# A change to a kernel

A Trainium2 kernel in Tile for eight cores. Each change is traced through the code before it is run; then its result is given, and at the end why.

## The inputs

From the reference program:

~~~python
D_MODEL = 1024
BATCH = 1
SEQ = 512
DEPTH = 2
CHUNK = 64
Q_BLOCK = 128
EPS = 1e-6
ML_HEADS = 4
ML_HD = 256
ML_W = ML_HEADS * ML_HD
ML_CONV = 4
GLA_HEADS = 4
GLA_DK = 64
GLA_DV = 128
GLA_WK = GLA_HEADS * GLA_DK
GLA_W = GLA_HEADS * GLA_DV
GLA_RANK = 16
GLA_TAU = 16.0
DSA_HEADS = 4
DSA_HD = 128
DSA_W = DSA_HEADS * DSA_HD
IDX_HEADS = 8
IDX_DIM = 64
TOPK_MAX = 256
REL_BUCKETS = 32
REL_MAX_DIST = 128
D_MIX = ML_W + GLA_W + DSA_W
COLUMN_LAYOUT = (
    ('ml_q', ML_W), ('ml_k', ML_W), ('ml_v', ML_W), ('ml_o', ML_W), ('ml_z', ML_W),
    ('ml_i', ML_HEADS), ('ml_f', ML_HEADS),
    ('gla_q', GLA_WK), ('gla_k', GLA_WK), ('gla_v', GLA_W), ('gla_a', GLA_RANK), ('gla_r', GLA_W),
    ('dsa_q', DSA_W), ('dsa_k', DSA_W), ('dsa_v', DSA_W), ('dsa_z', DSA_W),
    ('idx_q', IDX_HEADS * IDX_DIM), ('idx_k', IDX_DIM), ('idx_w', IDX_HEADS),
)
N_IN = sum(width for _, width in COLUMN_LAYOUT)
kernel_name = 'hybrid_mlstm_gla_dsa_block'
def setup_float32(seed: int = 0) -> dict:
    key = jax.random.key(0)
    ks = jax.random.split(key, 16)
    f32 = jnp.float32
    def nrm(k, shape, scale):
        return jax.random.normal(k, shape, f32) * scale
    x = nrm(ks[0], (BATCH, SEQ, D_MODEL), 1.0)
    norm_g = 1.0 + nrm(ks[1], (DEPTH, D_MODEL), 0.02)
    w_in = nrm(ks[2], (DEPTH, D_MODEL, N_IN), D_MODEL ** -0.5)
    ml_conv_w = nrm(ks[3], (DEPTH, ML_CONV, 2 * ML_W), ML_CONV ** -0.5)
    ml_conv_b = nrm(ks[4], (DEPTH, 2 * ML_W), 0.02)
    ml_b_i = nrm(ks[5], (DEPTH, ML_HEADS), 0.1)
    ml_b_f = jnp.linspace(3.0, 6.0, ML_HEADS, dtype=f32)[None, :] + nrm(ks[6], (DEPTH, ML_HEADS), 0.1)
    ml_norm_g = 1.0 + nrm(ks[7], (DEPTH, ML_W), 0.02)
    gla_w_a = nrm(ks[8], (DEPTH, GLA_RANK, GLA_WK), GLA_RANK ** -0.5)
    gla_b_a = nrm(ks[9], (DEPTH, GLA_WK), 0.02)
    gla_norm_g = 1.0 + nrm(ks[10], (DEPTH, GLA_W), 0.02)
    dsa_q_g = 1.0 + nrm(ks[11], (DEPTH, DSA_HD), 0.02)
    dsa_k_g = 1.0 + nrm(ks[12], (DEPTH, DSA_HD), 0.02)
    w_out = nrm(ks[13], (DEPTH, D_MIX, D_MODEL), D_MIX ** -0.5)
    rel_bias = nrm(ks[14], (REL_BUCKETS, DSA_HEADS), 0.2)
    return {'x': x, 'norm_g': norm_g, 'w_in': w_in, 'ml_conv_w': ml_conv_w, 'ml_conv_b': ml_conv_b,
            'ml_b_i': ml_b_i, 'ml_b_f': ml_b_f, 'ml_norm_g': ml_norm_g, 'gla_w_a': gla_w_a,
            'gla_b_a': gla_b_a, 'gla_norm_g': gla_norm_g, 'dsa_q_g': dsa_q_g, 'dsa_k_g': dsa_k_g,
            'w_out': w_out, 'rel_bias': rel_bias}
def setup_float32(seed=0):
    import zlib
    import numpy as np
    out = dict(_drawn_inputs(seed))
    spreads = {}
    factors = {'ml_conv_b': 7.647,
     'ml_b_i': 64.0,
     'ml_norm_g': 4.67,
     'gla_b_a': 8.0,
     'gla_norm_g': 7.009,
     'dsa_q_g': 8.0,
     'dsa_k_g': 8.0,
     'rel_bias': 19.316}
    for name, (base, spread) in spreads.items():
        noise = np.random.default_rng([zlib.crc32(name.encode()), seed]).standard_normal(out[name].shape)
        drawn = base * np.exp(spread * noise) if base else spread * noise
        out[name] = jnp.asarray(drawn.astype(out[name].dtype))
    for name, factor in factors.items():
        out[name] = (out[name] * factor).astype(out[name].dtype)
    return out
def setup_inputs():
    return {k: jnp.asarray(v).astype(jnp.bfloat16) for k, v in setup_float32(0).items()}
~~~

## The kernel

This version passes the check below. Parts that the changes do not touch are left out, as marked.

~~~python
import math
import numpy as np
import ml_dtypes
from concourse import mybir, bass
ACT = mybir.ActivationFunctionType
ALU = mybir.AluOpType
AX = mybir.AxisListType
bf = mybir.dt.bfloat16
f32 = mybir.dt.float32
EPS = 1e-6
G8 = [list(range(8))]
OFF = {}
_o = 0
for _n, _w in (
    ("ml_q", 1024), ("ml_k", 1024), ("ml_v", 1024), ("ml_o", 1024), ("ml_z", 1024), ("ml_i", 4), ("ml_f", 4),
    ("gla_q", 256), ("gla_k", 256), ("gla_v", 512), ("gla_a", 16), ("gla_r", 512),
    ("dsa_q", 512), ("dsa_k", 512), ("dsa_v", 512), ("dsa_z", 512), ("idx_q", 512), ("idx_k", 64), ("idx_w", 8),
):
    OFF[_n] = _o
    _o += _w
ML = dict(q=0, k=256, v=512, o=768, z=1024, i=1280, f=1281, dk=1282, dv=1410)
GD = dict(iq=0, ik=512, iw=576, gq=584, gk=648, gv=712, gr=840, ga=968, dq=984, dz=1496)
WCOLS = 2008
NR = 8
NEG = -1e30
BIGN = -1e18
def input_shard_spec():
    return {}
# ... lines 29 to 53 left out
def kernel(tc, ins, outs):
    nc = tc.nc
    V, S, P, T, SY = nc.vector, nc.scalar, nc.gpsimd, nc.tensor, nc.sync
# ... lines 57 to 65 left out
    c_trd = nc.inline_tensor(np.concatenate([tri - mid, mid, 1.0 - mid, np.ones((128, 1), np.float32)], 1).astype(np.float32), name="c_trd")
# ... lines 67 to 73 left out
    c_io = nc.inline_tensor(np.concatenate([np.tile(np.arange(8.0), (128, 1)), np.where(r < 64, -1 / 16, 1 / 16)[:, None], np.where(r < 64, np.log(0.125), 0.0)[:, None]], 1).astype(np.float32), name="c_io")
    with tc.sbuf_pool(name="sb", bufs=1) as sp, tc.psum_pool(name="ps", bufs=1) as pp, tc.tile_pool(name="dr", bufs=1, space=bass.MemoryType.DRAM) as dp:
        def mm(shape=(128, 512)):
            return pp.tile(list(shape), f32, name="mm", tag="mm", bufs=4)
        def tp(shape=(128, 512)):
            return pp.tile(list(shape), bf, name="tp", tag="tp", bufs=2)
        def ac(shape=(128, 512)):
            return pp.tile(list(shape), f32, name="ac", tag="ac", bufs=2)
        def tpf(shape=(128, 512)):
            return pp.tile(list(shape), f32, name="tpf", tag="tp", bufs=2)
        pools = [sp]
        def st(shape, dt=f32, name=None, **kw):
            return pools[-1].tile(list(shape), dt, name=name, **kw)
        keep = st
        def perm(shape, dt=f32, name=None, **kw):
            return sp.tile(list(shape), dt, name=name, **kw)
        def local(fn, nm, *a):
            with tc.sbuf_pool(name=nm, bufs=1, reuse_waits="tile") as q:
                pools.append(q)
                fn(*a)
                pools.pop()
        xs = st([128, 4, 1024], bf, "xs", tag="big")
        xv = ins["x"][0].rearrange("(n p) d -> p n d", p=128)
        idb = st([128, 128], bf, "idb")
        S.dma_start(out=idb[:], in_=c_idb[:, :])
# ... lines 99 to 111 left out
        S.dma_start(out=g0[:], in_=ins["norm_g"][0].rearrange("(k p) -> p k", p=128))
        S.dma_start(out=ohs[:], in_=c_oh[:, bass.ds(384 - hd * 128, 640)])
        S.dma_start(out=rbs[:], in_=ins["rel_bias"][:, :])
# ... lines 115 to 118 left out
        trd = st([128, 131], f32, "trd")
        aT = st([17, 512], bf, "aT")
# ... lines 121 to 129 left out
        mhalf = st([128, 4], f32, "mhalf")
        P.memset(mhalf[:], -0.5)
        W = [st([128, 8, WCOLS], bf, f"W{l}") for l in range(2)]
# ... lines 133 to 137 left out
        scr = dp.tile([128 * 2560], bf, name="scr")
        g0f = st([128, 8], f32, "g0f")
        def warm_pe(k, ps=None):
            if ps is None:
                ps = mm()
            for _ in range(k):
                T.matmul(ps[:], lhsT=wz[:, 0:128], rhs=wz[:], start=True, stop=True)
        def rsq(out, in_, n):
            P.tensor_scalar(out, in_, 1.0 / n, EPS, ALU.mult, ALU.add)
            P.tensor_tensor(out=out, in0=out, in1=mhalf[: out.shape[0], : out.shape[1]], op=ALU.pow)
        rs = st([128, 4], f32, "rs")
# ... lines 149 to 152 left out
        PE = mybir.EngineType.PE
        POOL = mybir.EngineType.Pool
        def rs_vec():
            V.tensor_scalar(hrs[:], rs[:], 0.5, None, ALU.mult)
            V.tensor_tensor(rs2[:], rs[:], rs[:], ALU.mult)
            V.tensor_scalar(rsh[:], rs2[:], 0.5, None, ALU.mult)
        def rs_small(l):
            if l == 1:
                V.tensor_reduce(ss[:], rxx_[1][:, :, :].rearrange("p r (a t) -> p t r a", a=2), AX.XY, ALU.add)
                rsq(rs[:], ss[:], 1024.0)
                rs_vec()
        def rs_bcast():
            r2 = st([128, 2, 4], bf, "rs_hl")
            rb = st([128, 2, 4, 128], bf, "rb_hl")
            V.tensor_copy(r2[:, 0, :], rs[:])
            V.tensor_tensor(r2[:, 1, :], rs[:], r2[:, 0, :], ALU.subtract)
            V.tensor_copy(rb[:], r2[:].unsqueeze(3).to_broadcast([128, 2, 4, 128]))
            return rb
        def rs_spread(ps, rb):
            for n in range(4):
                for a in range(2):
                    T.matmul(ps[:, n * 128:(n + 1) * 128], lhsT=rb[:, a, n, :], rhs=idb[:], start=a == 0, stop=a == 1)
# ... lines 175 to 182 left out
        PRE = tc.manual_schedule(engines={mybir.EngineType.DVE, mybir.EngineType.Activation})
# ... lines 184 to 186 left out
        def sq(n):
            S.activation(sqj[:], xs[:, n, :], ACT.Square, accum_out=ss[:, n:n + 1])
        pts = [pp.tile([128, 2, 512], bf, name="xt", tag=tg, bufs=nb) for tg, nb in (("mm", 4),) * 4 + (("tp", 2),) * 2 + (("ac", 2),)]
# ... lines 190 to 213 left out
        X = [xg0[:, k, :] for k in range(8)]
        Xall = xg0[:, :, :]
        def load(l, dst, src, n):
            wv = ins["w_in"][l].rearrange("(k p) c -> p k c", p=128)
            return W[l][:, :, dst:dst + n], wv[:, :, src]
        def ml_loads(l):
            def ld(nm):
                o, i = load(l, ML[nm], bass.ds(hd * 256 + OFF["ml_" + nm], 256), 256)
                SY.dma_start(out=o, in_=i)
# ... lines 223 to 248 left out
        def gd_loads(l, c, part):
            def small(o, i):
                SY.dma_start(out=o, in_=i)
            def head(nm, col, n):
                o, i = load(l, GD[nm], bass.ds(hd * n + OFF[col], n), n)
                SY.dma_start(out=o, in_=i)
            if part == 0:
                c.wa = perm([17, 128], bf, f"wa{l}")
                c.small = perm([128, 4], bf, f"gsm{l}")
                c.ikk = sp.tile([128, 8, 128], bf, name=f"ikk{l}", tag=f"ikk{l}")
                o, i = load(l, GD["iw"], slice(OFF["idx_w"], OFF["idx_w"] + 8), 8)
                wv = ins["w_in"][l].rearrange("(k p) c -> p k c", p=128)[:, :, OFF["idx_k"]:OFF["idx_k"] + 64]
                for a in range(2):
                    SY.dma_start(out=c.ikk[:, :, a * 64:(a + 1) * 64], in_=wv)
                SY.dma_start(out=o, in_=i)
                for a in range(2):
                    o, i = load(l, a * 256, slice(OFF["idx_q"] + a * 256, OFF["idx_q"] + a * 256 + 256), 256)
                    SY.dma_start(out=o, in_=i)
            elif part == 1:
                head("gv", "gla_v", 128)
                head("gr", "gla_r", 128)
            elif part == 2:
                head("gq", "gla_q", 64)
                head("gk", "gla_k", 64)
            elif part == 5:
                o, i = load(l, GD["ga"], slice(OFF["gla_a"], OFF["gla_a"] + 16), 16)
                small(o, i)
                for a in range(2):
                    small(c.wa[0:16, a * 64:(a + 1) * 64], ins["gla_w_a"][l][:, bass.ds(hd * 64, 64)])
                    small(c.wa[16:17, a * 64:(a + 1) * 64], ins["gla_b_a"][l:l + 1, bass.ds(hd * 64, 64)])
                small(c.small[:, 1:2], ins["gla_norm_g"][l][bass.ds(hd * 128, 128)].unsqueeze(1))
                small(c.small[:, 2:3], ins["dsa_q_g"][l].unsqueeze(1))
                small(c.small[:, 3:4], ins["dsa_k_g"][l].unsqueeze(1))
            else:
                nm = "q" if part == 3 else "z"
                o, i = load(l, GD["d" + nm], slice(OFF["dsa_" + nm], OFF["dsa_" + nm] + 512), 512)
                SY.dma_start(out=o, in_=i)
        def wo_loads(l):
            cs = bass.ds(pid * 128, 128)
            w = ins["w_out"][l]
            for a in range(2):
                SY.dma_start(out=wo[-1][:, 8 * a:8 * a + 8, :], in_=w[1024 * a:1024 * a + 1024, cs].rearrange("(k p) c -> p k c", p=128))
        def proj(c, w, ct):
            ps = mm()
            for k in range(8):
                T.matmul(ps[:], lhsT=w[:, k, ct * 128:(ct + 1) * 128], rhs=X[k], start=k == 0, stop=k == 7)
            pre = st([128, 515], bf, f"pre{ct}")
            V.memset(pre[:, 0:3], 0.0)
            V.tensor_tensor(pre[:, 3:515], ps[:], rbc[:], ALU.mult)
            c.pres[ct] = pre
# ... lines 299 to 323 left out
            def pb_(n):
                pb = mm()
                for k in range(8):
                    T.matmul(pb[:, 0:258], lhsT=X[k][:, n * 128:(n + 1) * 128], rhs=w[:, k, 1024:1282], start=k == 0, stop=k == 7)
                V.tensor_scalar(c.ifc[:, :, n], pb[:, 256:258], rs[:, n:n + 1], None, ALU.mult)
                tz = st([128, 256], f32, "tz", tag="tz", bufs=2)
                S.activation(tz[:], pb[:, 0:256], ACT.Tanh, scale=hrs[:, n:n + 1])
                V.scalar_tensor_tensor(c.zz[:, n, :], tz[:], 1.0, pb[:, 0:256], ALU.add, ALU.mult)
# ... lines 332 to 368 left out
            def conv_fin(ct):
                cv = c.cv[ct]
                th = st([128, 512], f32, "th", tag="th", bufs=2)
                S.activation(th[:], cv[:], ACT.Tanh, scale=0.5)
                qk = st([128, 512], bf, f"qk{ct}")
                V.scalar_tensor_tensor(qk[:], th[:], 1.0, cv[:], ALU.add, ALU.mult)
                c.qk[ct] = qk
# ... lines 376 to 387 left out
            def pa_(n):
                pa = mm()
                for k in range(8):
                    T.matmul(pa[:], lhsT=X[k][:, n * 128:(n + 1) * 128], rhs=w[:, k, 512:1024], start=k == 0, stop=k == 7)
                S.activation(c.vt[:, n, 0:256], pa[:, 0:256], ACT.Copy, scale=rs[:, n:n + 1])
                S.activation(c.to[:, n, :], pa[:, 256:512], ACT.Tanh, scale=hrs[:, n:n + 1])
# ... lines 394 to 411 left out
            def gate1():
                lf = c.lf
                Fp = tpf((128, 4))
                T.matmul(Fp[:], lhsT=trif, rhs=lf[:, 0:4], start=True, stop=False)
                T.matmul(Fp[:], lhsT=onesf[:], rhs=lf[:, 4:8], start=False, stop=True)
                V.tensor_copy(Fs[:], Fp[:])
                V.tensor_tensor(a[:], li[:], Fs[:], ALU.subtract)
                V.tensor_copy(ab[:], a[:].unsqueeze(2).to_broadcast([128, 4, 128]))
# ... lines 420 to 464 left out
        def ml_e(c):
            c.E = []
            for i in range(4):
                n = 512 - 128 * i
                E = st([128, n], f32, f"E{i}", tag=f"E{i}")
# ... lines 470 to 474 left out
        def ml_qk(c, i):
            n = 512 - 128 * i
            ps = mm()
            for d in range(2):
                T.matmul(ps[:, 0:n], lhsT=c.qk[2 + d][:, i * 128:(i + 1) * 128], rhs=c.qk[d][:, i * 128:], start=d == 0, stop=d == 1)
            wt = st([128, n], bf, f"Wt{i}")
            V.scalar_tensor_tensor(wt[:], ps[:, 0:n], 1.0 / 64.0, c.E[i][:], ALU.mult, ALU.mult)
            c.Wt.append(wt)
        def ml3_init(c):
            c.w4 = st([128, 4, 256], f32, "w4", tag="w4")
            c.den = st([128, 4], f32, "den", tag="den")
            c.ssr = st([128, 4], f32, "ssr", tag="ssr")
            c.junk = st([128, 256], bf, "junk", tag="junk")
            c.junk2 = st([128, 256], bf, "junk2", tag="junk2")
            c.t2 = st([128, 4], f32, "t2", tag="t2")
            c.nd = st([128, 4, 128], bf, "nd", tag="nd")
            c.yb = st([128, 4, 256], bf, "yb", tag="yb")
# ... lines 492 to 527 left out
        def gd1(l, c):
            w = W[l]
            c.xo = keep([128, 8, 128], bf, "xo")
            rs_small(l)
            ikk = c.ikk
            c.iqT = iqT = keep([128, 8, 128], bf, "iqT")
            P.memset(iqT[:], 0.0)
            V.tensor_copy(c.xo[:], Xall[:, :, bass.ds(hd * 128, 128)])
            c.ro = keep([128, 2], f32, "ro")
            V.tensor_copy(c.ro[:, 0:1], rs[:, bass.ds(hd, 1)])
            V.tensor_copy(c.ro[:, 1:2], hrs[:, bass.ds(hd, 1)])
            c.epr = epr = keep([128, 1], f32, "epr")
            V.tensor_scalar(epr[:], c.ro[:, 0:1], c.ro[:, 0:1], 1.0 / EPS, ALU.mult, ALU.mult)
            V.reciprocal(epr[:], epr[:])
            ps = mm()
            for k in range(8):
                T.matmul(ps[:], lhsT=ikk[:, k, :], rhs=X[k], start=k == 0, stop=k == 7)
            c.ikT = ikT = keep([128, 512], bf, "ikT")
            V.tensor_copy(ikT[:], ps[:])
            c.rb = rs_bcast()
            pw = ac((128, 8))
            for k in range(8):
                T.matmul(pw[:], lhsT=c.xo[:, k, :], rhs=w[:, k, GD["iw"]:GD["iw"] + 8], start=k == 0, stop=k == 7)
            c.aiw = aiw = keep([128, 8], f32, "aiw")
            c.sgn = sgn = keep([128, 8], bf, "sgn")
            S.activation(aiw[:], pw[:], ACT.Abs)
            S.activation(sgn[:], pw[:], ACT.Sign)
            if l == 0:
                br = ac()
                for h in range(4):
                    ps = (tpf, tpf, ac, mm)[h]()
                    T.matmul(ps[:], lhsT=rb128[:, h, :], rhs=ohs[:, 0:512], start=True, stop=True)
                    S.activation(bsb[:, h, 0:512], ps[:], ACT.Copy)
                    T.matmul(br[:, h * 128:(h + 1) * 128], lhsT=rb128[:, h, :], rhs=ohs[:, 512:640], start=True, stop=True)
                S.activation(bsb[:, :, 512:640], br[:].rearrange("p (a b) -> p a b", a=4), ACT.Copy)
        def bias_stores(part):
            if part == 0:
                SY.dma_start(out=scr[:].rearrange("(p f) -> p f", p=128), in_=bsb[:].rearrange("p a b -> p (a b)"))
                return
            skew = scr[127:127 + 128 * 2559].rearrange("(p f) -> p f", f=2559)
            for h in range(4):
                SY.dma_start(out=biasT[:, h, :], in_=skew[:, h * 640:h * 640 + 512])
        def bis(c, i, jf):
            s, cnt, xx, ux = c.s, c.cnt, c.xx, c.ux
            if i == 0:
                V.tensor_scalar(jf[:], s[:], 2.0 ** (NR - 1), 0.0, ALU.is_ge, ALU.add, accum_out=cnt[:, 0:1])
                V.tensor_scalar(xx[:, 1:2], cnt[:, 0:1], 127.5, 0.5, ALU.is_ge, ALU.add)
            else:
                V.scalar_tensor_tensor(jf[:], s[:], 2.0 ** (i - NR), xx[:, i:i + 1].to_broadcast([128, 512]), ALU.mult, ALU.is_ge, accum_out=cnt[:, i:i + 1])
                V.tensor_scalar(ux[:, i:i + 1], xx[:, i:i + 1], 2.0, 0.5 if i < NR - 1 else 1.0, ALU.mult, ALU.subtract)
                V.scalar_tensor_tensor(xx[:, i + 1:i + 2], cnt[:, i:i + 1], 127.5, ux[:, i:i + 1], ALU.is_ge, ALU.add)
        CUT = 6
        def gd2(l, c):
            w = W[l]
            iqT, ikT, aiw, sgn = c.iqT, c.ikT, c.aiw, c.sgn
            dsg = st([128, 8, 128], bf, "dsg")
            V.tensor_tensor(dsg[:], idb[:].unsqueeze(1).to_broadcast([128, 8, 128]), sgn[:].unsqueeze(2).to_broadcast([128, 8, 128]), ALU.mult)
            for q2 in range(2):
                ps = mm((128, 256))
                for q in range(2):
                    for k in range(8):
# ... lines 589 to 594 left out
            def score(h):
                ps = mm()
                T.matmul(ps[:], lhsT=iqT[:, h, :], rhs=ikT[:], start=True, stop=True)
                rh = st([128, 512], bf, "rh", tag="rh", bufs=4)
                if h % 2 == 0:
                    S.activation(rh[:], ps[:], ACT.Relu, scale=aiw[:, h:h + 1])
                else:
                    V.tensor_scalar(rh[:], ps[:], 0.0, aiw[:, h:h + 1], ALU.max, ALU.mult)
                rhs_[h] = rh
            at = st([128, 4, 16], bf, "at")
            score(0)
            score(1)
            pr = ac()
            rs_spread(pr, c.rb)
            score(2)
            radm = st([128, 512], f32, "radm")
            V.tensor_tensor(radm[:], pr[:], admT[:, 512:1024], ALU.mult)
            sc = ac()
            pga = tpf((128, 64))
            for h in range(8):
                T.matmul(sc[:], lhsT=dsg[:, h, :], rhs=rhs_[h][:], start=h == 0, stop=h == 7)
                if h + 3 < 8:
                    score(h + 3)
            for n in range(4):
                for k in range(8):
                    T.matmul(pga[:, n * 16:(n + 1) * 16], lhsT=X[k][:, n * 128:(n + 1) * 128], rhs=w[:, k, GD["ga"]:GD["ga"] + 16], start=k == 0, stop=k == 7)
            for n in range(4):
                S.activation(at[:, n, :], pga[:, n * 16:(n + 1) * 16], ACT.Copy, scale=rs[:, n:n + 1])
            sm = st([128, 512], f32, "sm", tag="sm")
            q = st([128, 8], f32, "qst")
            V.scalar_tensor_tensor(sm[:], sc[:], 1.0, radm[:], ALU.mult, ALU.mult, accum_out=q[:, 0:1])
            sn = st([128, 512], f32, "sn")
            P.tensor_tensor(out=sn[:], in0=sm[:], in1=admT[:, 0:512], op=ALU.add)
            V.tensor_scalar(q[:, 1:2], q[:, 0:1], rowc[:, 0:1], None, ALU.mult)
            c.jf = jf = keep([128, 512], bf, "jf")
            V.scalar_tensor_tensor(jf[:], sm[:], q[:, 1:2], zer[:].to_broadcast([128, 512]), ALU.add, ALU.max, accum_out=q[:, 2:3])
            V.tensor_scalar(q[:, 3:4], q[:, 1:2], 0.0, rowc[:, 1:2], ALU.max, ALU.mult)
            V.tensor_tensor(q[:, 4:5], q[:, 3:4], q[:, 2:3], ALU.subtract)
            c.s = s = keep([128, 512], f32, "sk")
            V.tensor_scalar(q[:, 6:7], q[:, 4:5], rowc[:, 3:4], 1e-12, ALU.mult, ALU.max)
            V.scalar_tensor_tensor(q[:, 5:6], q[:, 4:5], rowc[:, 2:3], q[:, 1:2], ALU.mult, ALU.add)
            V.reciprocal(q[:, 7:8], q[:, 6:7])
            V.tensor_scalar(s[:], sn[:], q[:, 5:6], q[:, 7:8], ALU.add, ALU.mult)
            c.smf = smf = keep([128, 4], f32, "smf")
            gqk = st([128, 1], f32, "gqk")
            P.tensor_copy(smf[:, 1:4], c.small[:, 1:4])
            P.tensor_scalar(gqk[:], smf[:, 2:3], smf[:, 3:4], 128.0 ** -0.5, ALU.mult, ALU.mult)
            c.uu = uu = keep([128, 512], f32, "uu")
            P.tensor_scalar(uu[:], s[:], -1.0, 2.0 ** NR + 1.0, ALU.mult, ALU.add)
            c.cnt = keep([128, NR], f32, "cnt")
            c.xx = keep([128, NR + 1], f32, "xx")
            c.ux = keep([128, NR], f32, "ux")
            c.gv = keep([128, 4, 128], bf, "gv")
            c.rr = keep([128, 4, 128], f32, "rr")
            c.tr = keep([128, 4, 128], f32, "tr")
            def vr(n):
                ps = (ac, ac, mm, tpf)[n]()
                for k in range(8):
                    T.matmul(ps[:, 0:256], lhsT=X[k][:, n * 128:(n + 1) * 128], rhs=w[:, k, GD["gv"]:GD["gv"] + 256], start=k == 0, stop=k == 7)
                return ps
            def vr_out(n, ps):
                S.activation(c.gv[:, n, :], ps[:, 0:128], ACT.Copy, scale=rs2[:, n:n + 1])
                S.activation(c.tr[:, n, :], ps[:, 128:256], ACT.Tanh, scale=hrs[:, n:n + 1])
                S.activation(c.rr[:, n, :], ps[:, 128:256], ACT.Copy)
            pat = tp()
            for n in range(4):
                T.transpose(pat[0:16, n * 128:(n + 1) * 128], at[:, n, :], idb[:])
            S.activation(aT[0:16, :], pat[0:16, :], ACT.Copy)
            pg = mm()
            pq = mm()
            def qkp(ks):
                for k in ks:
                    T.matmul(pq[:], lhsT=w[:, k, GD["gq"]:GD["gq"] + 128], rhs=X[k], start=k == 0, stop=k == 7)
            qkp(range(4))
            for n in range(4):
                T.matmul(pg[:, n * 128:(n + 1) * 128], lhsT=aT[:, n * 128:(n + 1) * 128], rhs=c.wa[:], start=True, stop=True)
            qkp(range(4, 8))
            e1 = st([128, 512], f32, "e1")
            la = st([128, 512], f32, "la")
            S.activation(e1[:], pg[:], ACT.Abs)
            S.activation(e1[:], e1[:], ACT.Exp, scale=-1.0)
            S.activation(la[:], pg[:], ACT.Relu, scale=-1.0)
            S.activation(e1[:], e1[:], ACT.Ln, bias=1.0)
            P.tensor_tensor(out=la[:], in0=la[:], in1=e1[:], op=ALU.add)
            pqc = st([128, 4, 128], f32, "pqc", tag="ju")
            S.activation(pqc[:].rearrange("p a b -> p (a b)"), pq[:], ACT.Copy)
            pq_ = mm()
            for k in range(8):
                T.matmul(pq_[:], lhsT=c.xo[:, k, :], rhs=w[:, k, GD["dq"]:GD["dq"] + 512], start=k == 0, stop=k == 7)
            qss = st([128, 4], f32, "qss")
            jg = st([128, 128], bf, "jg")
            for h in range(4):
                S.activation(jg[:], pq_[:, h * 128:(h + 1) * 128], ACT.Square, accum_out=qss[:, h:h + 1])
            v = [vr(0), vr(1)]
            dps = [mm((128, 2, 131)) for _ in range(2)]
            for n in range(4):
                T.matmul(dps[n // 2][:, n % 2, :], lhsT=la[:, n * 128:(n + 1) * 128], rhs=trd[:], start=True, stop=True)
            v += [vr(2), vr(3)]
            c.v, c.vr_out = v, vr_out
            vr_out(0, v[0])
            P.tensor_scalar(qss[:], qss[:], 1.0 / 128.0, c.epr[:], ALU.mult, ALU.add)
            P.tensor_tensor(out=qss[:], in0=qss[:], in1=mhalf[:], op=ALU.pow)
            Ex = st([128, 4, 128], f32, "Ex")
            c.pe = pe_ = keep([128, 2, 4], f32, "pe_")
            for a in range(2):
                S.activation(Ex[:, 2 * a:2 * a + 2, :], dps[a][:, :, 0:128], ACT.Exp, scale=io8[:, 8:9], bias=io8[:, 9:10])
            P.tensor_scalar(Ex[:], Ex[:], math.exp(80.0), math.exp(-80.0), ALU.min, ALU.max)
            for a in range(2):
                b = slice(2 * a, 2 * a + 2)
                S.activation(pe_[0:64, 0, b], dps[a][0:64, :, 128], ACT.Exp, scale=-1.0 / 16)
                S.activation(pe_[64:128, 0, b], dps[a][64:128, :, 129], ACT.Exp, scale=-1.0 / 16)
                S.activation(pe_[:, 1, b], dps[a][:, :, 130], ACT.Exp, scale=-1.0 / 16)
            c.qkI = qkI = keep([128, 4, 128], bf, "qkI")
            P.tensor_tensor(out=qkI[:], in0=pqc[:], in1=Ex[:], op=ALU.mult)
            c.qkB = qkB = keep([128, 4, 128], bf, "qkB")
            P.tensor_tensor(out=qkB[:], in0=qkI[:], in1=pe_[:, 0, :].unsqueeze(2).to_broadcast([128, 4, 128]), op=ALU.mult)
            vr_out(1, v[1])
            qn = st([128, 4, 128], bf, "qn")
            pt = tp()
            for h in range(4):
                S.activation(qn[:, h, :], pq_[:, h * 128:(h + 1) * 128], ACT.Copy, scale=qss[:, h:h + 1])
                T.transpose(pt[:, h * 128:(h + 1) * 128], qn[:, h, :], idb[:])
            pk = mm()
            T.matmul(pk[0:64, :], lhsT=idb[64:128, 64:128], rhs=qkI[64:128, :, :], start=True, stop=True)
            c.kI = kI = keep([64, 4, 128], bf, "kI")
            S.activation(kI[:].rearrange("p a b -> p (a b)"), pk[0:64, :], ACT.Copy)
            c.qT = keep([128, 4, 128], bf, "qT")
            S.activation(c.qT[:].rearrange("p a b -> p (a b)"), pt[:], ACT.Copy, scale=gqk[:])
            c.pz = pz = ac()
            for k in range(8):
                T.matmul(pz[:], lhsT=c.xo[:, k, :], rhs=w[:, k, GD["dz"]:GD["dz"] + 512], start=k == 0, stop=k == 7)
            c.A = A = ac()
            for n in range(4):
                T.matmul(A[:, n * 128:(n + 1) * 128], lhsT=kI[:, n, :], rhs=qkI[0:64, n, :], start=True, stop=True)
            c.ptb = ptb = tp()
            for n in range(4):
                T.transpose(ptb[:, n * 64:(n + 1) * 64], qkB[64:128, n, :], idb[64:128, 64:128])
            c.kBt = kBt = keep([128, 4, 64], bf, "kBt")
            S.activation(kBt[:].rearrange("p a b -> p (a b)"), ptb[:, 0:256], ACT.Copy)
            for i in range(CUT):
                bis(c, i, jf)
        def gd3(l, c, kvr):
            pz = c.pz
            s, uu, gv, rr, tr, smf, qkI, qkB, pe_ = c.s, c.uu, c.gv, c.rr, c.tr, c.smf, c.qkI, c.qkB, c.pe
            L = []
            def logits(h):
                ps = mm()
                L.append(ps)
                T.matmul(ps[:], lhsT=c.qT[:, h, :], rhs=kvr[:, h, 0:512], start=True, stop=False)
                T.matmul(ps[:], lhsT=idb[:], rhs=biasT[:, h, :], start=False, stop=False)
            vr_out, v, A, kBt = c.vr_out, c.v, c.A, c.kBt
            vr_out(2, v[2])
            vr_out(3, v[3])
            sps = tpf()
            for n in range(3):
                T.matmul(sps[0:64, n * 128:(n + 1) * 128], lhsT=kBt[:, n, :], rhs=gv[:, n, :], start=True, stop=True)
            Sf = st([64, 3, 128], f32, "Sf")
            sft = st([64, 128], f32, "sft")
            S.activation(Sf[:].rearrange("p a b -> p (a b)"), sps[0:64, 0:384], ACT.Copy)
            for h in range(4):
                logits(h)
# ... lines 756 to 759 left out
            P.tensor_tensor(out=rr[:], in0=rr[:], in1=tr[:], op=ALU.add)
            jf = c.jf
            for i in range(CUT, NR):
                bis(c, i, jf)
            zd = st([128, 512], f32, "zd", tag="sm")
            cc8 = st([128, 4], f32, "cc8")
            ju = st([128, 512], f32, "ju", tag="ju")
            base = c.xx[:, NR:NR + 1]
            V.tensor_scalar(jf[:], s[:], base, 0.0, ALU.is_ge, ALU.add, accum_out=cc8[:, 0:1])
            V.scalar_tensor_tensor(ju[:], s[:], base, uu[:], ALU.is_ge, ALU.mult)
            AT = st([128, 4, 128], bf, "AT")
            V.tensor_tensor(AT[:], A[:].rearrange("p (a b) -> p a b", a=4), trif.unsqueeze(1).to_broadcast([128, 4, 128]), ALU.mult)
            Sb = st([64, 3, 128], bf, "Sb")
            S.activation(Sb[:].rearrange("p a b -> p (a b)"), Sf[:].rearrange("p a b -> p (a b)"), ACT.Copy)
            tzd = st([128, 512], f32, "tzd")
            S.activation(tzd[:], pz[:], ACT.Tanh, scale=c.ro[:, 1:2])
# ... lines 776 to 791 left out
            PT = [st([128, 512], bf, f"PT{h}") for h in range(4)]
# ... lines 793 to 806 left out
            def mx(h):
                V.tensor_reduce(nmx[:, h:h + 1], L[h][:], AX.X, ALU.max, negate=True)
            def ex(h):
                S.activation(Pm[h][:], L[h][:], ACT.Exp, bias=nmx[:, h:h + 1], accum_out=smx[:, h:h + 1])
            def trp(h):
                pts[h] = tp()
                for n in range(4):
                    T.transpose(pts[h][:, n * 128:(n + 1) * 128], Pm[h][:, n * 128:(n + 1) * 128], idb[:])
            def cpt(h):
                V.tensor_copy(PT[h][:], pts[h][:])
            def pv(h):
                if h % 2 == 0:
                    po.append((ac, mm)[h // 2]((128, 256)))
                for n in range(4):
                    T.matmul(po[h // 2][:, (h % 2) * 128:(h % 2) * 128 + 128], lhsT=PT[h][:, n * 128:(n + 1) * 128], rhs=kvr[:, h, 512 + n * 128:640 + n * 128], start=n == 0, stop=n == 3)
            def cfs(a, b):
                V.reciprocal(cf[:, a:b], smx[:, a:b])
                V.tensor_scalar(cf[:, a:b], cf[:, a:b], c.ro[:, 1:2], None, ALU.mult)
            def ydh(h):
                V.scalar_tensor_tensor(yd[:, h, :], po[h // 2][:, (h % 2) * 128:(h % 2) * 128 + 128], cf[:, h:h + 1], zd[:, h * 128:(h + 1) * 128], ALU.mult, ALU.mult)
# ... lines 827 to 830 left out
            ptg = pp.tile([128, 512], bf, name="ptg", tag="mm", bufs=4)
            ptz = pp.tile([128, 512], bf, name="ptz", tag="mm", bufs=4)
# ... lines 833 to 860 left out
        admT = st([128, 1024], bf, "admT")
        rowc = st([128, 4], f32, "rowc")
        io8 = st([128, 10], f32, "io8")
        x1 = st([128, 2, 512], bf, "x1", tag="x1")
        def gather(dst, src, body=None):
            with tc.collective(replica_groups=G8, shared_outs=[dst[:]], sems=1) as cc:
                inc = cc.remote_dma_broadcast_einops(dst[:], src, remote_sem=cc.sems[0], repeat="R p f -> S p R f")
                if body is not None:
                    body()
                cc.wait_inc(cc.sems[0], inc, acquire=[dst[:]])
        def const_loads(a):
            if a == 0:
                SY.dma_start(out=admT[:], in_=c_adm[bass.ds(hd * 128, 128), :])
                SY.dma_start(out=rowc[:], in_=c_row[bass.ds(hd * 128, 128), :])
            else:
                SY.dma_start(out=trm[:], in_=c_tri[:, :])
                SY.dma_start(out=io8[:], in_=c_io[:, :])
                SY.dma_start(out=gown[:], in_=ins["norm_g"][1][bass.ds(pid * 128, 128)].unsqueeze(1))
        gate = st([128, 2], bf, "gate")
        def after(dst):
            SY.dma_start(out=gate[0:1, 0:1], in_=dst[0:1, 0, 0:1])
        ctx = [[None, Ctx()], [None, Ctx()]]
        rxx_ = []
        GE = {mybir.EngineType.DVE, mybir.EngineType.Activation}
        for l in range(2):
# ... lines 886 to 890 left out
            with tc.collective(replica_groups=G8, shared_outs=[kvr[:], yA[:], yB[:]], sems=3) as cc:
                def send(i):
                    dst, src = ((kvr, kvs), (yA, ysA), (yB, ysB))[i]
                    return cc.remote_dma_broadcast_einops(dst[:], src[:], remote_sem=cc.sems[i], repeat="R p f -> S p R f")
                def recv(i):
                    cc.wait_inc(cc.sems[i], incs[i], acquire=[(kvr, yA, yB)[i][:]])
                incs = [0, 0, 0]
                def ml_arm():
# ... lines 899 to 901 left out
                    def send_a():
                        incs[1] = send(1)
# ... lines 904 to 906 left out
                    if l == 0:
                        SY.dma_start(out=gate[0:1, 0:1], in_=m.pres[2][0:1, 0:1])
                        ctx[1][0] = ml_loads(1)
                    else:
                        after(rxx_[0])
                    wo_loads(l)
                    recv(0)
                def gd_arm():
                    gd1(l, c)
                    incs[0] = send(0)
                    if l == 0:
                        gd_loads(0, c, 3)
                        bias_stores(0)
                        gd_loads(0, c, 4)
                        bias_stores(1)
                    gd2(l, c)
                    recv(0)
                    if l == 0:
                        wo_loads(0)
                        after(kvr)
                        for part in (0, 5, 3):
                            gd_loads(1, ctx[1][1], part)
                    gd3(l, c, kvr)
                    incs[1] = send(1)
                    gd4(l, c, kvr)
                    incs[2] = send(2)
                    warm_pe((8, 8)[l])
                with tc.If(pid < 4) as cond:
                    if l == 0:
                        ctx[0][0] = ml_loads(0)
                        const_loads(1)
                    local(ml_arm, f"ml_{l}")
                with cond.Else():
                    if l == 0:
                        gd_loads(0, c, 0)
                        const_loads(0)
                        gd_loads(0, c, 5)
                        gd_loads(0, c, 2)
                        gd_loads(0, c, 1)
                        SY.dma_start(out=trd[:], in_=c_trd[:, :])
                        const_loads(1)
                    else:
                        after(rxx_[0])
                        for part in (2, 1, 4):
                            gd_loads(1, c, part)
                        wo_loads(1)
                    with tc.manual_schedule(engines=GE):
# ... lines 954 to 958 left out
            if l == 0:
# ... lines 960 to 1005 left out
                X = [rxx[:, k, :] for k in range(8)]
                Xall = rxx[:, :, :]
            else:
# ... lines 1009 to 1029 left out
                with tc.collective(replica_groups=G8, shared_outs=[fin[0], fin[1]], sems=2) as cc:
# ... lines 1031 to 1044 left out
                    for q in range(2):
                        cc.wait_inc(cc.sems[q], incs[q], acquire=[fin[q]])
                for q in range(2):
                    for n in (2 * q, 2 * q + 1):
# ... lines 1049 to 1055 left out
~~~

## The check

Each version is built for the chip and then run in the instruction-level simulator with its race detector on. The run must end, and the outputs must be finite and agree with the reference within bounds. A version can fail by a data race, a semaphore race, a deadlock, NaN or inf, wrong values, a read of memory that it has not written, or a refusal by the build. The simulator fills memory that was never written with NaN and refuses most reads of bytes that still belong to an earlier tile. Tile gives a tile its slot at its first write; tiles of one tag take their slots in the order in which the code first writes them, while other ready work may be reordered; a deadlock over slots is found when the kernel is built.

## Change 1, to the kernel above

~~~diff
--- before.py
+++ after.py
@@ -260,6 +260,8 @@
                 wv = ins["w_in"][l].rearrange("(k p) c -> p k c", p=128)[:, :, OFF["idx_k"]:OFF["idx_k"] + 64]
                 for a in range(2):
                     SY.dma_start(out=c.ikk[:, :, a * 64:(a + 1) * 64], in_=wv)
+                o2, i2 = load(l, GD["ga"], slice(OFF["gla_a"], OFF["gla_a"] + 16), 16)
+                SY.dma_start(out=o2, in_=i2)
                 SY.dma_start(out=o, in_=i)
                 for a in range(2):
                     o, i = load(l, a * 256, slice(OFF["idx_q"] + a * 256, OFF["idx_q"] + a * 256 + 256), 256)
@@ -271,11 +273,10 @@
                 head("gq", "gla_q", 64)
                 head("gk", "gla_k", 64)
             elif part == 5:
-                o, i = load(l, GD["ga"], slice(OFF["gla_a"], OFF["gla_a"] + 16), 16)
-                small(o, i)
                 for a in range(2):
                     small(c.wa[0:16, a * 64:(a + 1) * 64], ins["gla_w_a"][l][:, bass.ds(hd * 64, 64)])
                     small(c.wa[16:17, a * 64:(a + 1) * 64], ins["gla_b_a"][l:l + 1, bass.ds(hd * 64, 64)])
+            elif part == 6:
                 small(c.small[:, 1:2], ins["gla_norm_g"][l][bass.ds(hd * 128, 128)].unsqueeze(1))
                 small(c.small[:, 2:3], ins["dsa_q_g"][l].unsqueeze(1))
                 small(c.small[:, 3:4], ins["dsa_k_g"][l].unsqueeze(1))
@@ -539,6 +540,8 @@
             c.epr = epr = keep([128, 1], f32, "epr")
             V.tensor_scalar(epr[:], c.ro[:, 0:1], c.ro[:, 0:1], 1.0 / EPS, ALU.mult, ALU.mult)
             V.reciprocal(epr[:], epr[:])
+            if l == 0:
+                warm_pe(4)
             ps = mm()
             for k in range(8):
                 T.matmul(ps[:], lhsT=ikk[:, k, :], rhs=X[k], start=k == 0, stop=k == 7)
@@ -552,10 +555,17 @@
             c.sgn = sgn = keep([128, 8], bf, "sgn")
             S.activation(aiw[:], pw[:], ACT.Abs)
             S.activation(sgn[:], pw[:], ACT.Sign)
+            c.at = at = keep([128, 4, 16], bf, "at")
+            pga = tpf((128, 64))
+            for n in range(4):
+                for k in range(8):
+                    T.matmul(pga[:, n * 16:(n + 1) * 16], lhsT=X[k][:, n * 128:(n + 1) * 128], rhs=w[:, k, GD["ga"]:GD["ga"] + 16], start=k == 0, stop=k == 7)
+            for n in range(4):
+                S.activation(at[:, n, :], pga[:, n * 16:(n + 1) * 16], ACT.Copy, scale=rs[:, n:n + 1])
             if l == 0:
                 br = ac()
                 for h in range(4):
-                    ps = (tpf, tpf, ac, mm)[h]()
+                    ps = (tpf, ac, mm, mm)[h]()
                     T.matmul(ps[:], lhsT=rb128[:, h, :], rhs=ohs[:, 0:512], start=True, stop=True)
                     S.activation(bsb[:, h, 0:512], ps[:], ACT.Copy)
                     T.matmul(br[:, h * 128:(h + 1) * 128], lhsT=rb128[:, h, :], rhs=ohs[:, 512:640], start=True, stop=True)
@@ -576,7 +586,7 @@
                 V.scalar_tensor_tensor(jf[:], s[:], 2.0 ** (i - NR), xx[:, i:i + 1].to_broadcast([128, 512]), ALU.mult, ALU.is_ge, accum_out=cnt[:, i:i + 1])
                 V.tensor_scalar(ux[:, i:i + 1], xx[:, i:i + 1], 2.0, 0.5 if i < NR - 1 else 1.0, ALU.mult, ALU.subtract)
                 V.scalar_tensor_tensor(xx[:, i + 1:i + 2], cnt[:, i:i + 1], 127.5, ux[:, i:i + 1], ALU.is_ge, ALU.add)
-        CUT = 6
+        CUT = 8
         def gd2(l, c):
             w = W[l]
             iqT, ikT, aiw, sgn = c.iqT, c.ikT, c.aiw, c.sgn
@@ -601,25 +611,32 @@
                 else:
                     V.tensor_scalar(rh[:], ps[:], 0.0, aiw[:, h:h + 1], ALU.max, ALU.mult)
                 rhs_[h] = rh
-            at = st([128, 4, 16], bf, "at")
+            pat = tp()
+            for n in range(4):
+                T.transpose(pat[0:16, n * 128:(n + 1) * 128], c.at[:, n, :], idb[:])
+            S.activation(aT[0:16, :], pat[0:16, :], ACT.Copy)
+            e1 = st([128, 512], f32, "e1")
+            la = st([128, 512], f32, "la")
             score(0)
             score(1)
-            pr = ac()
-            rs_spread(pr, c.rb)
+            pg = tpf()
+            for n in range(4):
+                T.matmul(pg[:, n * 128:(n + 1) * 128], lhsT=aT[:, n * 128:(n + 1) * 128], rhs=c.wa[:], start=True, stop=True)
+            S.activation(e1[:], pg[:], ACT.Abs)
             score(2)
+            S.activation(la[:], pg[:], ACT.Relu, scale=-1.0)
             radm = st([128, 512], f32, "radm")
-            V.tensor_tensor(radm[:], pr[:], admT[:, 512:1024], ALU.mult)
             sc = ac()
-            pga = tpf((128, 64))
             for h in range(8):
                 T.matmul(sc[:], lhsT=dsg[:, h, :], rhs=rhs_[h][:], start=h == 0, stop=h == 7)
                 if h + 3 < 8:
                     score(h + 3)
-            for n in range(4):
-                for k in range(8):
-                    T.matmul(pga[:, n * 16:(n + 1) * 16], lhsT=X[k][:, n * 128:(n + 1) * 128], rhs=w[:, k, GD["ga"]:GD["ga"] + 16], start=k == 0, stop=k == 7)
-            for n in range(4):
-                S.activation(at[:, n, :], pga[:, n * 16:(n + 1) * 16], ACT.Copy, scale=rs[:, n:n + 1])
+                if h == 1:
+                    pr = ac()
+                    rs_spread(pr, c.rb)
+                    V.tensor_tensor(radm[:], pr[:], admT[:, 512:1024], ALU.mult)
+                    S.activation(e1[:], e1[:], ACT.Exp, scale=-1.0)
+            S.activation(e1[:], e1[:], ACT.Ln, bias=1.0)
             sm = st([128, 512], f32, "sm", tag="sm")
             q = st([128, 8], f32, "qst")
             V.scalar_tensor_tensor(sm[:], sc[:], 1.0, radm[:], ALU.mult, ALU.mult, accum_out=q[:, 0:1])
@@ -635,10 +652,11 @@
             V.scalar_tensor_tensor(q[:, 5:6], q[:, 4:5], rowc[:, 2:3], q[:, 1:2], ALU.mult, ALU.add)
             V.reciprocal(q[:, 7:8], q[:, 6:7])
             V.tensor_scalar(s[:], sn[:], q[:, 5:6], q[:, 7:8], ALU.add, ALU.mult)
-            c.smf = smf = keep([128, 4], f32, "smf")
-            gqk = st([128, 1], f32, "gqk")
-            P.tensor_copy(smf[:, 1:4], c.small[:, 1:4])
-            P.tensor_scalar(gqk[:], smf[:, 2:3], smf[:, 3:4], 128.0 ** -0.5, ALU.mult, ALU.mult)
+            P.tensor_tensor(out=la[:], in0=la[:], in1=e1[:], op=ALU.add)
+            if l == 0:
+                SY.dma_start(out=gatef[:], in_=s[0:1, 0:1])
+                gd_loads(0, c, 4)
+                bias_stores(1)
             c.uu = uu = keep([128, 512], f32, "uu")
             P.tensor_scalar(uu[:], s[:], -1.0, 2.0 ** NR + 1.0, ALU.mult, ALU.add)
             c.cnt = keep([128, NR], f32, "cnt")
@@ -656,28 +674,23 @@
                 S.activation(c.gv[:, n, :], ps[:, 0:128], ACT.Copy, scale=rs2[:, n:n + 1])
                 S.activation(c.tr[:, n, :], ps[:, 128:256], ACT.Tanh, scale=hrs[:, n:n + 1])
                 S.activation(c.rr[:, n, :], ps[:, 128:256], ACT.Copy)
-            pat = tp()
-            for n in range(4):
-                T.transpose(pat[0:16, n * 128:(n + 1) * 128], at[:, n, :], idb[:])
-            S.activation(aT[0:16, :], pat[0:16, :], ACT.Copy)
-            pg = mm()
             pq = mm()
-            def qkp(ks):
-                for k in ks:
-                    T.matmul(pq[:], lhsT=w[:, k, GD["gq"]:GD["gq"] + 128], rhs=X[k], start=k == 0, stop=k == 7)
-            qkp(range(4))
-            for n in range(4):
-                T.matmul(pg[:, n * 128:(n + 1) * 128], lhsT=aT[:, n * 128:(n + 1) * 128], rhs=c.wa[:], start=True, stop=True)
-            qkp(range(4, 8))
-            e1 = st([128, 512], f32, "e1")
-            la = st([128, 512], f32, "la")
-            S.activation(e1[:], pg[:], ACT.Abs)
-            S.activation(e1[:], e1[:], ACT.Exp, scale=-1.0)
-            S.activation(la[:], pg[:], ACT.Relu, scale=-1.0)
-            S.activation(e1[:], e1[:], ACT.Ln, bias=1.0)
-            P.tensor_tensor(out=la[:], in0=la[:], in1=e1[:], op=ALU.add)
-            pqc = st([128, 4, 128], f32, "pqc", tag="ju")
+            for k in range(8):
+                T.matmul(pq[:], lhsT=w[:, k, GD["gq"]:GD["gq"] + 128], rhs=X[k], start=k == 0, stop=k == 7)
+            pqc = st([128, 4, 128], f32, "pqc")
             S.activation(pqc[:].rearrange("p a b -> p (a b)"), pq[:], ACT.Copy)
+            dps = [mm((128, 2, 131)) for _ in range(2)]
+            for n in range(4):
+                T.matmul(dps[n // 2][:, n % 2, :], lhsT=la[:, n * 128:(n + 1) * 128], rhs=trd[:], start=True, stop=True)
+            Ex = st([128, 4, 128], f32, "Ex")
+            c.pe = pe_ = keep([128, 2, 4], f32, "pe_")
+            for a in range(2):
+                S.activation(Ex[:, 2 * a:2 * a + 2, :], dps[a][:, :, 0:128], ACT.Exp, scale=io8[:, 8:9], bias=io8[:, 9:10])
+            for a in range(2):
+                b = slice(2 * a, 2 * a + 2)
+                S.activation(pe_[0:64, 0, b], dps[a][0:64, :, 128], ACT.Exp, scale=-1.0 / 16)
+                S.activation(pe_[64:128, 0, b], dps[a][64:128, :, 129], ACT.Exp, scale=-1.0 / 16)
+                S.activation(pe_[:, 1, b], dps[a][:, :, 130], ACT.Exp, scale=-1.0 / 16)
             pq_ = mm()
             for k in range(8):
                 T.matmul(pq_[:], lhsT=c.xo[:, k, :], rhs=w[:, k, GD["dq"]:GD["dq"] + 512], start=k == 0, stop=k == 7)
@@ -685,53 +698,50 @@
             jg = st([128, 128], bf, "jg")
             for h in range(4):
                 S.activation(jg[:], pq_[:, h * 128:(h + 1) * 128], ACT.Square, accum_out=qss[:, h:h + 1])
-            v = [vr(0), vr(1)]
-            dps = [mm((128, 2, 131)) for _ in range(2)]
-            for n in range(4):
-                T.matmul(dps[n // 2][:, n % 2, :], lhsT=la[:, n * 128:(n + 1) * 128], rhs=trd[:], start=True, stop=True)
-            v += [vr(2), vr(3)]
-            c.v, c.vr_out = v, vr_out
-            vr_out(0, v[0])
-            P.tensor_scalar(qss[:], qss[:], 1.0 / 128.0, c.epr[:], ALU.mult, ALU.add)
-            P.tensor_tensor(out=qss[:], in0=qss[:], in1=mhalf[:], op=ALU.pow)
-            Ex = st([128, 4, 128], f32, "Ex")
-            c.pe = pe_ = keep([128, 2, 4], f32, "pe_")
-            for a in range(2):
-                S.activation(Ex[:, 2 * a:2 * a + 2, :], dps[a][:, :, 0:128], ACT.Exp, scale=io8[:, 8:9], bias=io8[:, 9:10])
-            P.tensor_scalar(Ex[:], Ex[:], math.exp(80.0), math.exp(-80.0), ALU.min, ALU.max)
-            for a in range(2):
-                b = slice(2 * a, 2 * a + 2)
-                S.activation(pe_[0:64, 0, b], dps[a][0:64, :, 128], ACT.Exp, scale=-1.0 / 16)
-                S.activation(pe_[64:128, 0, b], dps[a][64:128, :, 129], ACT.Exp, scale=-1.0 / 16)
-                S.activation(pe_[:, 1, b], dps[a][:, :, 130], ACT.Exp, scale=-1.0 / 16)
+            for i in range(4):
+                bis(c, i, jf)
+            V.tensor_scalar(Ex[:], Ex[:], math.exp(80.0), math.exp(-80.0), ALU.min, ALU.max)
             c.qkI = qkI = keep([128, 4, 128], bf, "qkI")
             P.tensor_tensor(out=qkI[:], in0=pqc[:], in1=Ex[:], op=ALU.mult)
             c.qkB = qkB = keep([128, 4, 128], bf, "qkB")
             P.tensor_tensor(out=qkB[:], in0=qkI[:], in1=pe_[:, 0, :].unsqueeze(2).to_broadcast([128, 4, 128]), op=ALU.mult)
+            P.tensor_scalar(qss[:], qss[:], 1.0 / 128.0, c.epr[:], ALU.mult, ALU.add)
+            P.tensor_tensor(out=qss[:], in0=qss[:], in1=mhalf[:], op=ALU.pow)
+            c.smf = smf = keep([128, 4], f32, "smf")
+            gqk = st([128, 1], f32, "gqk")
+            P.tensor_copy(smf[:, 1:4], c.small[:, 1:4])
+            P.tensor_scalar(gqk[:], smf[:, 2:3], smf[:, 3:4], 128.0 ** -0.5, ALU.mult, ALU.mult)
+            v = [vr(0), vr(1)]
+            vr_out(0, v[0])
             vr_out(1, v[1])
-            qn = st([128, 4, 128], bf, "qn")
-            pt = tp()
-            for h in range(4):
-                S.activation(qn[:, h, :], pq_[:, h * 128:(h + 1) * 128], ACT.Copy, scale=qss[:, h:h + 1])
-                T.transpose(pt[:, h * 128:(h + 1) * 128], qn[:, h, :], idb[:])
             pk = mm()
             T.matmul(pk[0:64, :], lhsT=idb[64:128, 64:128], rhs=qkI[64:128, :, :], start=True, stop=True)
             c.kI = kI = keep([64, 4, 128], bf, "kI")
             S.activation(kI[:].rearrange("p a b -> p (a b)"), pk[0:64, :], ACT.Copy)
+            v += [vr(2)]
+            c.A = A = ac()
+            for n in range(4):
+                T.matmul(A[:, n * 128:(n + 1) * 128], lhsT=kI[:, n, :], rhs=qkI[0:64, n, :], start=True, stop=True)
+            c.ptb = ptb = pp.tile([128, 512], bf, name="ptb", tag="mm", bufs=4)
+            for n in range(4):
+                T.transpose(ptb[:, n * 64:(n + 1) * 64], qkB[64:128, n, :], idb[64:128, 64:128])
+            qn = st([128, 4, 128], bf, "qn")
+            for h in range(4):
+                S.activation(qn[:, h, :], pq_[:, h * 128:(h + 1) * 128], ACT.Copy, scale=qss[:, h:h + 1])
+            c.kBt = kBt = keep([128, 4, 64], bf, "kBt")
+            S.activation(kBt[:].rearrange("p a b -> p (a b)"), ptb[:, 0:256], ACT.Copy)
+            v += [vr(3)]
+            c.v, c.vr_out = v, vr_out
+            pt = tp()
+            for h in range(4):
+                T.transpose(pt[:, h * 128:(h + 1) * 128], qn[:, h, :], idb[:])
             c.qT = keep([128, 4, 128], bf, "qT")
+            vr_out(2, v[2])
             S.activation(c.qT[:].rearrange("p a b -> p (a b)"), pt[:], ACT.Copy, scale=gqk[:])
             c.pz = pz = ac()
             for k in range(8):
                 T.matmul(pz[:], lhsT=c.xo[:, k, :], rhs=w[:, k, GD["dz"]:GD["dz"] + 512], start=k == 0, stop=k == 7)
-            c.A = A = ac()
-            for n in range(4):
-                T.matmul(A[:, n * 128:(n + 1) * 128], lhsT=kI[:, n, :], rhs=qkI[0:64, n, :], start=True, stop=True)
-            c.ptb = ptb = tp()
-            for n in range(4):
-                T.transpose(ptb[:, n * 64:(n + 1) * 64], qkB[64:128, n, :], idb[64:128, 64:128])
-            c.kBt = kBt = keep([128, 4, 64], bf, "kBt")
-            S.activation(kBt[:].rearrange("p a b -> p (a b)"), ptb[:, 0:256], ACT.Copy)
-            for i in range(CUT):
+            for i in range(4, CUT):
                 bis(c, i, jf)
         def gd3(l, c, kvr):
             pz = c.pz
@@ -743,7 +753,6 @@
                 T.matmul(ps[:], lhsT=c.qT[:, h, :], rhs=kvr[:, h, 0:512], start=True, stop=False)
                 T.matmul(ps[:], lhsT=idb[:], rhs=biasT[:, h, :], start=False, stop=False)
             vr_out, v, A, kBt = c.vr_out, c.v, c.A, c.kBt
-            vr_out(2, v[2])
             vr_out(3, v[3])
             sps = tpf()
             for n in range(3):
@@ -763,7 +772,7 @@
                 bis(c, i, jf)
             zd = st([128, 512], f32, "zd", tag="sm")
             cc8 = st([128, 4], f32, "cc8")
-            ju = st([128, 512], f32, "ju", tag="ju")
+            ju = st([128, 512], f32, "ju")
             base = c.xx[:, NR:NR + 1]
             V.tensor_scalar(jf[:], s[:], base, 0.0, ALU.is_ge, ALU.add, accum_out=cc8[:, 0:1])
             V.scalar_tensor_tensor(ju[:], s[:], base, uu[:], ALU.is_ge, ALU.mult)
@@ -877,6 +886,8 @@
                 SY.dma_start(out=io8[:], in_=c_io[:, :])
                 SY.dma_start(out=gown[:], in_=ins["norm_g"][1][bass.ds(pid * 128, 128)].unsqueeze(1))
         gate = st([128, 2], bf, "gate")
+        gatef = st([1, 1], f32, "gatef")
+        tiny = st([1, 1], bf, "tiny")
         def after(dst):
             SY.dma_start(out=gate[0:1, 0:1], in_=dst[0:1, 0, 0:1])
         ctx = [[None, Ctx()], [None, Ctx()]]
@@ -913,18 +924,22 @@
                     recv(0)
                 def gd_arm():
                     gd1(l, c)
-                    incs[0] = send(0)
                     if l == 0:
                         gd_loads(0, c, 3)
                         bias_stores(0)
-                        gd_loads(0, c, 4)
-                        bias_stores(1)
+                        SY.dma_start(out=trd[:], in_=c_trd[:, :])
+                        gd_loads(0, c, 1)
+                        const_loads(1)
+                        gd_loads(0, c, 6)
+                    col = GD["dq"] if l == 0 else GD["gr"]
+                    P.tensor_copy(tiny[:], W[l][0:1, 0, col:col + 1])
+                    incs[0] = send(0)
                     gd2(l, c)
                     recv(0)
                     if l == 0:
                         wo_loads(0)
                         after(kvr)
-                        for part in (0, 5, 3):
+                        for part in (0, 5, 6):
                             gd_loads(1, ctx[1][1], part)
                     gd3(l, c, kvr)
                     incs[1] = send(1)
@@ -939,15 +954,12 @@
                 with cond.Else():
                     if l == 0:
                         gd_loads(0, c, 0)
+                        gd_loads(0, c, 5)
                         const_loads(0)
-                        gd_loads(0, c, 5)
                         gd_loads(0, c, 2)
-                        gd_loads(0, c, 1)
-                        SY.dma_start(out=trd[:], in_=c_trd[:, :])
-                        const_loads(1)
                     else:
                         after(rxx_[0])
-                        for part in (2, 1, 4):
+                        for part in (2, 3, 1, 4):
                             gd_loads(1, c, part)
                         wo_loads(1)
                     with tc.manual_schedule(engines=GE):
~~~

### Trace

1. Hunks in order.
 - gd_loads: the `ga` load moves to part 0; `wa` stays in part 5; the `small` loads become part 6.
 - gd1: `warm_pe(4)` at l == 0 (tag mm); `at`/`pga` move in from gd2 (tag tp); the bias helper tiles become `(tpf, ac, mm, mm)`.
 - CUT goes from 6 to 8.
 - gd2 head: `pat` (tp) and `pg` (now tpf) come early; `pr` (ac) moves inside the score loop at h == 1; Exp/Ln are spread around it.
 - gd2 middle: a `gatef` DMA, then part 4 and `bias_stores(1)`; `smf`/`gqk` move later; `pqc` leaves tag ju; `dps`, Ex and pe_ move earlier; the clamp goes from P to V; bis is split 0–3 and 4–7.
 - gd2 tail: `ptb` moves to tag mm; the order of A, pt, pz and vr_out changes.
 - gd3: `vr_out(2)` removed, `ju` untagged.
 - New tiles `gatef`, `tiny`; `send(0)` moves after loads and a `tiny` copy; the load order of both layers changes.

2. Are all load parts still issued before their readers?
 - Layer 0: Else issues 0, 5, const_loads(0), 2. gd_arm after gd1 issues 3, bias_stores(0), trd, 1, const_loads(1), 6. gd2 issues 4 and bias_stores(1).
 - Readers: gd1's `pga` reads GD["ga"] columns 968..983, written in part 0. `pg` reads `c.wa` (part 5). `pq` reads gq and gk (part 2). `dps` reads `trd`, and Ex reads `io8`, both loaded in gd_arm ahead of gd2. `pq_` reads dq (3), `vr` reads gv/gr (1), `smf` reads `c.small` (6), `pz` reads dz (4), traced earlier in gd2.
 - Layer 1: (0, 5, 6) during layer 0, then (2, 3, 1, 4). All seven parts appear once, and part 0, which creates `c.wa` and `c.small`, is first.
 - In part 0 the new names `o2, i2` leave the pending `o, i` of idx_w intact.

3. Does anything read `io8`, `trm` or `trd` between their old and new positions? The printed gd1 names none of them. Lines 954 to 958 are left out and cannot be checked. The pid < 4 arm keeps its own const_loads(1).

4. Gate copies. `P.tensor_copy(tiny[:], W[l][0:1, 0, col:col + 1])` has shape [1,1], bf16, SBUF to SBUF, which is legal on GpSimd. At l = 0, column 984 is written by part 3 just above; at l = 1, column 840 is written by part 1 in the Else. `gatef` is f32 and so is `s`, so the HWDGE copy does not cast. `s` is written by the V.tensor_scalar before it. Could the SY queue block itself there? `s` needs sc, radm, admT and rowc, all from DMAs traced earlier; part 4, behind the gate, is needed only by pz. No cycle arises.

5. PSUM in gd1, l == 0. Tag ac (2 slots): `pw`, then `br`, then the h = 1 helper. At that third write `pw` is released by the Abs and Sign activations already in the code; `br` keeps its slot until its final copy. Tag tp: `pga` and the h = 0 helper, two slots. Tag mm: warm tile, ikT tile, two helpers, each evacuated before reuse; the warm tile has no reader to wait for.

6. PSUM in gd2 head. `pat` reuses `pga`, released by the four `at` copies. `pg` reuses the h = 0 helper, released by its bsb copy (at l = 1 earlier releases serve). `sc` is first written at h = 0 and `pr` at h = 1: two ac slots, with br and the helper evacuated in gd1. The score loop: score(h+3) needs the rh buffer of score(h−1), whose sc matmul was issued in the previous trip. At h = 0 the fourth buffer is free, at h = 1 rh of 0 is released, and at h = 4 score(7) takes rh of 3.
 Does `rs_spread` inside sc's open accumulation disturb it? `pr` is a different bank, and the Trainium skill's PSUM page confines what a first matmul clears to its own bank. Within pr each column group finishes (a = 0, then a = 1) before the next starts, so clearing the bits loses nothing.

7. PSUM in gd2 tail.
 - mm: pq, dps0, dps1, pq_ fill four slots. pk takes pq's (freed by the pqc copy), v[2] takes dps0's and ptb dps1's (freed by the Ex and pe_ activations, written before). pq_ is held until qn.
 - ac: v[0], v[1] follow sc (freed by sm) and pr (freed by radm). A follows vr_out(0), pz follows vr_out(1), both written earlier.
 - tp: v[3] and pt follow pat and pg; sps in gd3 can take the slot that vr_out(3) or the qT copy releases.
 - gd3 logits need four mm slots: pq_ freed by qn, pk by kI, v[2] by vr_out(2) in gd2, ptb by kBt. Would ptb still be live there? The printed readers end at kBt, and the gd3 unpack line does not take it; gd3 is partly unseen.
 Every release precedes its reuse in code order, so no slot cycle follows from the pinned V and S orders.

8. Does the pinned order of V and S cross? V: s, bis 0–3, Ex clamp, bis 4–7. S: pqc, Ex, pe_, squares, vr_out(0), vr_out(1), kI, qn, kBt, vr_out(2), qT. kI waits for pk, which waits for qkI, which waits for the clamp, which waits for Ex, earlier on S. qn waits for qss on P, placed before. Each edge points forward in the text.

9. Values. Exp of −|x|, Ln(1+e), plus Relu(−x) keep their order on e1 and la, and the P add follows Ln in code; dps reads la after it. The clamp has the same limits on V; the f32 immediates, about 5.5e34 and 1.8e-35, are representable. bis runs 0..7 once each: 4 + 4 in gd2 and `range(8, 8)` empty in gd3; the threshold `xx[:, 8:9]` comes from i = 7. cnt, xx, ux and jf are created before bis(0). gqk precedes qT; c.smf is still set in gd2.

10. PSUM rules for ptb: bf16 [128,512] is 1024 bytes in a 2 KiB slot, transposes write unit-step columns of even length 64, and ptg already has that form in this tag. dps is 262 × 4 = 1048 bytes, within one bank.

11. Bias path: bias_stores(0) reads bsb after gd1; bias_stores(1) reads scr, a tracked tile, and fills biasT before logits. Its skew ends at 127 + 128 × 2559 = 327679, inside 327680 elements.

12. SBUF growth: pqc and ju no longer share, +2048 bytes per partition in the arm's pool, plus two padded tiny tiles. The total cannot be formed because many tiles are left out.

13. send(0) is later but still before recv(0), and `incs[0]` is assigned before the wait reads it. The `tiny` copy waits on a local load, at l = 1 one issued behind `after(rxx_[0])`, which needs only the arrivals of the earlier gather, so peers are delayed without a circular wait.

14. Weighing: no step ended in a fault. The riskiest new access is ptb taking a mm slot that logits then needs, closed by the `kBt` copy from `ptb[:, 0:256]`. Residual risk lies in 2 KiB more SBUF and in unseen lines 954–958. The forecast is that the version passes.

Verdict before the run: it passes the check (chance of passing: 82 in 100).

### Result

The version passed the check.

## Why change 1 passed

A near version read memory that it had not written, or went out of bounds:

~~~text
concourse.bass_interp.WorkerFailure: Worker process crashed during simulation: 5 (exit code 1), 6 (exit code 1), 8 (exit code 1)
Worker 5 raised RuntimeError: Attempt to read data for sbuf tensor W0_146 (id: 26) accessed memory that's uninitialized
(The other workers' errors are in this exception's `raised`, and on stderr.)
~~~

From that version to this one:

~~~diff
--- before.py
+++ after.py
@@ -654,4 +654,8 @@
             V.tensor_scalar(s[:], sn[:], q[:, 5:6], q[:, 7:8], ALU.add, ALU.mult)
             P.tensor_tensor(out=la[:], in0=la[:], in1=e1[:], op=ALU.add)
+            if l == 0:
+                SY.dma_start(out=gatef[:], in_=s[0:1, 0:1])
+                gd_loads(0, c, 4)
+                bias_stores(1)
             c.uu = uu = keep([128, 512], f32, "uu")
             P.tensor_scalar(uu[:], s[:], -1.0, 2.0 ** NR + 1.0, ALU.mult, ALU.add)
@@ -934,7 +938,4 @@
                     recv(0)
                     if l == 0:
-                        SY.dma_start(out=gatef[:], in_=c.s[0:1, 0:1])
-                        gd_loads(0, c, 4)
-                        bias_stores(1)
                         wo_loads(0)
                         after(kvr)
~~~

The break that the near version shows is a late load of `dz`. At layer 0 `gd_loads(0, c, 4)` fills `W[0]` columns 1496 to 2007. Their printed reader is the `pz` matmul near the end of `gd2`, with `rhs=w[:, k, GD["dz"]:GD["dz"] + 512]`. Tile orders a read after writes already traced; it cannot wait for a write the code issues later. This version calls part 4 inside `gd2`, right after `s` and `la`, so the DMA precedes `pz` in the code and the matmul waits for it. The `gatef` copy ahead of it needs only `s`, whose inputs do not depend on `dz`, so no cycle forms.

The near version differs only in placement: the same three lines, with `c.s` for `s`, stood after `gd2(l, c)` and `recv(0)`. There `pz` read columns that nothing had written, matching "sbuf tensor W0_146" and "uninitialized". The message names `W0` but not the columns or the instruction. The diff moves no other load of `W0`, and the version with that load moved passes, so the unwritten columns are those of `dz`; `pz` is their printed reader. The rule comes from the code's order and the message. Hunk 1 puts the load before the reader; hunk 2 removes it from behind.

On a chip. No chip run of this version is shown, and a pass in the simulator leaves that open.

The trace in hindsight. Step 2 decided it, with "`pz` reads dz (4), traced earlier in gd2"; step 4 closed the added gate's cycle. The recounts hold: seven parts per layer, 1048 bytes for `dps`, 1024 for `ptb`, skew end 327679 of 327680, and 2048 bytes more for untying `pqc` from `ju`. Step 14 named `ptb` as the riskiest access, while the near run shows that the place of the `dz` load could break the version. Steps 3, 7 and 12 rested partly on left-out lines. The pass settles, for the build and simulator, the SBUF space, the lines 954 to 958 and the later use of `ptb`'s slot.

To carry over. When a change splits or delays weight loads, list each column range with its first reader and check that the load is issued earlier in the code, including inside the function that reads it; also check that a DMA gating the load does not depend on that reader.
